# A change to a kernel

A Trainium2 kernel in Tile. Each change is traced through the code before it is run; then its result is given, and at the end why.

## The inputs

From the reference program:

~~~python
D_MODEL = 1024
BATCH = 1
SEQ = 1024
DEPTH = 1
CTX_LEN = 256
GRID_W = 64
HEAD_DIM = 64
BRANCH_WIDTH = 512
N_BRANCH = 3
A_HEADS = 8
A_KV_HEADS = 2
WINDOW = 128
B_HEADS = 8
B_KV_HEADS = 2
C_HEADS = 4
C_DK = 128
C_DV = 128
CHUNK = 64
BLOCK = 128
D_FF = 2816
CONV_W = 3
ROPE_THETA = 10000.0
AXIS_ROPE_DIM = HEAD_DIM // 2
N_MOD = 6
EPS = 1e-6
NEG_BIG = -1e30
PROJ_SIZES = (A_HEADS * HEAD_DIM, A_KV_HEADS * HEAD_DIM, A_KV_HEADS * HEAD_DIM,
              B_HEADS * HEAD_DIM, B_KV_HEADS * HEAD_DIM, B_KV_HEADS * HEAD_DIM,
              C_HEADS * C_DK, C_HEADS * C_DK, C_HEADS * C_DK, C_HEADS * C_DV, C_HEADS * C_DV,
              N_BRANCH * D_MODEL)
PROJ_WIDTH = sum(PROJ_SIZES)
kernel_name = 'hybrid_gated_swa_axial_hgrn2_dit'
_drawn_inputs = setup_inputs
def setup_inputs(seed: int = 0) -> dict:
    key = jax.random.key(seed)
    ks = jax.random.split(key, 22)
    nrm = lambda k, shape, s: jax.random.normal(k, shape, jnp.float32) * s
    L = DEPTH
    return {
        'x': nrm(ks[0], (BATCH, SEQ, D_MODEL), 1.0),
        'c': nrm(ks[1], (BATCH, D_MODEL), 1.0),
        'ctx': nrm(ks[2], (BATCH, CTX_LEN, D_MODEL), 1.0),
        'c_ctx': nrm(ks[3], (D_MODEL,), 1.0),
        'w_mod': nrm(ks[4], (L, D_MODEL, N_MOD * D_MODEL), 0.5 * D_MODEL ** -0.5),
        'b_mod': nrm(ks[5], (L, N_MOD * D_MODEL), 0.02),
        'norm_mix': 1.0 + nrm(ks[6], (L, D_MODEL), 0.05),
        'norm_ffn': 1.0 + nrm(ks[7], (L, D_MODEL), 0.05),
        'w_in': nrm(ks[8], (L, D_MODEL, PROJ_WIDTH), D_MODEL ** -0.5),
        'sink_a': nrm(ks[9], (L, A_HEADS), 0.5),
        'qn_b': 1.0 + nrm(ks[10], (L, HEAD_DIM), 0.05),
        'kn_b': 1.0 + nrm(ks[11], (L, HEAD_DIM), 0.05),
        'lb_fwd': nrm(ks[12], (L, C_HEADS * C_DK), 1.0),
        'lb_bwd': nrm(ks[13], (L, C_HEADS * C_DK), 1.0),
        'gn_c': 1.0 + nrm(ks[14], (L, C_DV), 0.05),
        'w_branch': nrm(ks[15], (L, N_BRANCH, BRANCH_WIDTH, D_MODEL), BRANCH_WIDTH ** -0.5),
        'w_out': nrm(ks[16], (L, D_MODEL, D_MODEL), D_MODEL ** -0.5),
        'w_up': nrm(ks[17], (L, D_MODEL, 2 * D_FF), D_MODEL ** -0.5),
        'w_dw': nrm(ks[18], (L, CONV_W, 2 * D_FF), CONV_W ** -0.5),
        'b_dw': nrm(ks[19], (L, 2 * D_FF), 0.02),
        'w_down': nrm(ks[20], (L, D_FF, D_MODEL), D_FF ** -0.5),
        'norm_final': 1.0 + nrm(ks[21], (D_MODEL,), 0.05),
    }
def setup_inputs(seed=0):
    import zlib
    import numpy as np
    out = dict(_drawn_inputs(seed))
    spreads = {}
    factors = {'ctx': 4.834,
     'b_mod': 2.888,
     'norm_mix': 6.753,
     'norm_ffn': 3.6,
     'sink_a': 8.0,
     'qn_b': 8.0,
     'kn_b': 8.0,
     'gn_c': 8.0,
     'b_dw': 22.115}
    for name, (base, spread) in spreads.items():
        noise = np.random.default_rng([zlib.crc32(name.encode()), seed]).standard_normal(out[name].shape)
        drawn = base * np.exp(spread * noise) if base else spread * noise
        out[name] = jnp.asarray(drawn.astype(out[name].dtype))
    for name, factor in factors.items():
        out[name] = (out[name] * factor).astype(out[name].dtype)
    return out
~~~

## The kernel

This version passes the check below. Parts that the changes do not touch are left out, as marked.

~~~python
import math
from contextlib import ExitStack
import numpy as np
import concourse.bass as bass
import concourse.tile as tile
from concourse import mybir
F32 = mybir.dt.float32
F32R = mybir.dt.float32r
U32 = mybir.dt.uint32
AF = mybir.ActivationFunctionType
ALU = mybir.AluOpType
AX = mybir.AxisListType
# ... lines 13 to 17 left out
L = 1024
LT = L // P
# ... lines 20 to 29 left out
GATES_A = 7
# ... lines 31 to 67 left out
def build(tc, ins, out):
    nc = tc.nc
    V, A, G, T, SP = nc.vector, nc.scalar, nc.gpsimd, nc.tensor, nc.sync
    with ExitStack() as top:
# ... lines 72 to 81 left out
        def cs(shape, name, dt=F32):
# ... lines 83 to 85 left out
        def mm2(name):
            return ps.tile([P, 2, 512], F32, tag="mm", name=name)
        def bank(tag, name, shape=(P, 4, P), dt=F32):
            return ps.tile(list(shape), dt, tag=tag, name=name)
        ones = cs([P, KT * 2], "ones")
        V.memset(ones, 1.0)
        mhalf = cs([P, 8], "mhalf")
        V.memset(mhalf, -0.5)
        cc = cs([P, KT, 2], "cc")
        lbr = cs([P, 8], "lbr")
        SP.dma_start(lbr, ins["lb"])
        SP.dma_start(cc, ins["cc"])
        tmpv = cs([P, KT, 2], "tmpv")
        scc = cs([P, KT, 2], "scc")
        gains = cs([P, 3, KT], "gains")
        SP.dma_start(gains, ins["gains"])
        bmod = cs([P, 48], "bmod")
# ... lines 103 to 105 left out
        gnc = cs([P, 1], "gnc")
        identr = ct([P, P], "identr", F32R)
        G.tensor_copy(identr, ident)
        mods = cs([P, 4, KT], "mods")
        af = cs([P, KT], "a_ffn")
        m01 = cs([P, KT, 2, 2], "m01")
        a01 = cs([P, KT, 2], "a01")
        lbs = cs([P, 3, 8], "lbs")
# ... lines 114 to 197 left out
        def rms_pow(r):
            V.tensor_scalar(out=r, in0=r, scalar1=1.0 / D, scalar2=EPS, op0=ALU.mult, op1=ALU.add)
            G.tensor_tensor(out=r, in0=r, in1=mhalf[:, :r.shape[1]], op=ALU.pow)
# ... lines 201 to 214 left out
        with ExitStack() as s0:
# ... lines 216 to 248 left out
            A.activation(tmpv, cc, AF.Sigmoid)
# ... lines 250 to 266 left out
            def turn(i):
                row = rows.pop(i)
# ... lines 269 to 396 left out
            def x_stats():
# ... lines 398 to 402 left out
                G.tensor_tensor(out=rl, in0=rl, in1=mhalf, op=ALU.pow)
# ... lines 404 to 419 left out
            def ctx_kv():
# ... lines 421 to 423 left out
                for br in range(2):
                    ws = [w_raw(ins["w_tm"][(br * 3 + 2) * 2 + kh], 4, 256) for kh in range(2)]
                    for tt in range(2):
                        z = bank("b", f"ckv{br}{tt}", (P, 256))
# ... lines 428 to 430 left out
                        kv = cp.tile([P, 256], F32, tag="ckvs", name=f"ckvs{br}{tt}", bufs=2)
                        if br == 0:
# ... lines 433 to 440 left out
                        SP.dma_start(kv_d[br][tt], kv)
# ... lines 442 to 446 left out
            xin.close()
            early = {("q", 0): proj("q", 0)}
            cp2 = Aligned(s0.enter_context(tc.tile_pool(name="cp2", bufs=1, reuse_waits="tile")))
            Fp = cF
            B = 1
            while B < LC:
                nb = LC // (2 * B)
                Kv = cK.rearrange("p d h (n r b) -> p d h n r b", r=2, b=B)
                Fv = Fp.rearrange("p d h (n r) -> p d h n r", r=2)
                for d in range(2):
                    K_ = Kv[:, d, :, :, d, :]
                    F_ = Fv[:, d, :, :, 1 - d, None].to_broadcast([P, CH, nb, B])
                    V.tensor_tensor(out=K_, in0=K_, in1=F_, op=ALU.mult)
                if 2 * B < LC:
                    Fn = cp2.tile([P, 2, CH, nb], F32, tag=f"cF{B}", name=f"cF{B}")
                    V.tensor_tensor(out=Fn, in0=Fv[:, :, :, :, 0], in1=Fv[:, :, :, :, 1], op=ALU.mult)
                    Fp = Fn
                B *= 2
            for h in range(CH):
                pt = bank("a", f"ckp{h}", (P, 2, 2, P))
                for d in range(2):
                    for c in range(2):
                        T.transpose(pt[:, d, c], cK[:, d, h, c * P:(c + 1) * P], ident)
                kt = cp2.tile([P, 2, 2, P], F32, tag="ckt", name=f"ckt{h}")
                A.copy(kt, pt)
                for d in range(2):
                    u = bank("b", f"cu{h}{d}", (P, P))
                    for c in range(2):
                        T.matmul(u, kt[:, d, c], cV[:, c, h], start=c == 0, stop=c == 1)
                    A.copy(st_ctx[:, h, d], u)
        def gate_unit(pool, n, i, mode, place=None, by=SP, func=None):
            w = w_unit(ins["w_cm"][U_C["gate"] + n * 8 + i], KT, P)
            for hf in range(2):
                if mode == "b":
                    z = bank("b", f"gz{n}{i}{hf}", (P, 512))
                else:
                    if hf == 0:
                        z2 = mm2(f"gz{n}{i}")
                    z = z2[:, hf]
                for k in range(KT):
                    gemm_cm(z, (w[0][:, k:k + 1], w[1][:, k:k + 1]), H, slice(hf * 512, hf * 512 + 512),
                            k0=k, first=k == 0, last=k == KT - 1)
                    if k < KT - 1:
                        yield
                if place is None or isinstance(place, tuple):
                    gs = pool.tile([P, 512], F32, name=f"gs{n}{i}{hf}",
                                   **(dict(tag=place[hf], bufs=1) if place else dict(tag="gs", bufs=2)))
                else:
                    gs = place[:, 0, hf * 512:hf * 512 + 512]
                if func is None:
                    A.copy(gs, z)
                else:
                    A.activation(gs, z, func)
                by.dma_start(gate_d[n, i][:, hf * 512:hf * 512 + 512], gs)
                yield
        def gate_units(pool, units, mode):
            for n, i in units:
                yield from gate_unit(pool, n, i, mode)
        def mod_rest(pool, js, bufs, gap=False):
            for j in js:
                acc = pool.tile([P, D], F32, tag="macc", name=f"macc{j}", bufs=1)
                for k in range(KT):
                    wm = pool.tile([P, D], F32, tag="wmr", name=f"wmr{j}{k}", bufs=bufs)
                    SP.dma_start(wm, ins["w_mod"][k * P:(k + 1) * P, (j + 2) * D:(j + 3) * D])
                    if k == 0:
                        V.tensor_scalar(out=acc, in0=wm, scalar1=scc[:, k, 0:1], scalar2=None, op0=ALU.mult)
                    else:
                        V.scalar_tensor_tensor(out=acc, in0=wm, scalar=scc[:, k, 0:1], in1=acc,
                                               op0=ALU.mult, op1=ALU.add)
                    yield
                if gap:
                    yield
                for hf in range(2):
                    pm2 = bank("a", f"pm2{j}{hf}")
                    for i in range(4):
                        T.transpose(pm2[:, i], acc[:, (hf * 4 + i) * P:(hf * 4 + i + 1) * P], ident)
                    V.reduce_sum(out=mods[:, j, hf * 4:hf * 4 + 4], in_=pm2, axis=AX.X)
                V.tensor_tensor(out=mods[:, j], in0=mods[:, j], in1=bmod[:, (j + 2) * 8:(j + 3) * 8], op=ALU.add)
                if j == 2:
                    V.scalar_tensor_tensor(out=af, in0=mods[:, 2], scalar=1.0, in1=gains[:, 1], op0=ALU.add, op1=ALU.mult)
# ... lines 527 to 533 stand in the diff
            SP.dma_start(masks, ins["hmask"])
            late = []
            for h in range(CH):
                late = hgrn_head(nc, c1, h, proj, early, mm2, bank, ident, masks, lb, oml, st_ctx, gnc, mhalf, y_d, late)
            for j, _ in enumerate(gate_unit(c1, *gates[0], "mm", c1.tile([P, 2, L], F32, tag="F1", name="g0"), G, AF.Sigmoid)):
                if late and j % 6 == 5:
                    late.pop(0)()
        stx.close()
        KQ = KT // 2
        LH = L // 2
        t1, t2 = slice(0, LH), slice(LH, L)
        def split(parts, src):
            A.copy(parts[0], src)
            V.tensor_tensor(out=parts[1], in0=src, in1=parts[0].bitcast(F32), op=ALU.subtract)
        def w_split(src, nk, ncol):
            cnt[0] += 1
            hi, lo = (wp.tile([P, 1024], F32R, tag=t, name=f"{t}{cnt[0]}", bufs=n)[:, :nk * ncol]
                      .rearrange("p (k n) -> p k n", k=nk) for t, n in (("wh", WH), ("wl", WL)))
            split((hi, lo), src)
            return hi, lo
        with ExitStack() as sp3:
            hs_ = Aligned(sp3.enter_context(tc.tile_pool(name="hs_", bufs=1, reuse_waits="tile")))
            p3 = Aligned(sp3.enter_context(tc.tile_pool(name="p3", bufs=2, side="right", reuse_waits="tile")))
            sub, add_ = ALU.subtract, ALU.add
            hb = {(a, b): [p[:, a * KQ:(a + 1) * KQ, (t1, t2)[b]] for p in H] for a in range(2) for b in range(2)}
            ht = {n: [hs_.tile([P, KQ, LH], F32R, tag=f"T{n}{p}", name=f"T{n}{p}") for p in "hl"] for n in (2, 1, 3, 4)}
            p3.tile([P, 512], F32, tag="hsq", name="hsq", bufs=1)
            p3.tile([P, 512], F32, tag="cs", name="cs0", bufs=1)
            p3.tile([P, 1024], F32, tag="s", name="s0", bufs=1)
            def ctile(nm):
                return p3.tile([P, 2, 512], F32, tag="c", name=f"c{nm}", bufs=5)
            def h_sums():
                f = {}
                def whole(a, b, k):
                    if (a, b) == (1, 1) or a == 0 and b * k != 2:
                        f[a, b, k] = ctile(f"h{a}{b}{k}")
                    else:
                        f[a, b, k] = p3.tile([P, 2, 512], F32, name=f"ch{a}{b}{k}", bufs=1,
                                             tag={(1, 2): "t12", (0, 0): "tbk", (0, 2): "tbq"}[b, k])
                    SP.dma_start(f[a, b, k], h_d[a * KQ + k:a * KQ + k + 2, :, (t1, t2)[b]].rearrange("k p t -> p k t"))
                def put(n, out, x, y, k):
                    V.tensor_tensor(out=out, in0=x, in1=y, op=sub)
                    split([p[:, k:k + 2] for p in ht[n]], out)
                for k in range(0, KQ, 2):
                    whole(0, 0, k)
                    whole(0, 1, k)
                    t = f[0, 0, k]
                    put(1, t, f[0, 1, k], t, k)
                for k in range(0, KQ, 2):
                    b, t = f[0, 1, k], f[0, 0, k]
                    whole(1, 1, k)
                    put(2, t, f[1, 1, k], t, k)
                    put(3, b, f[1, 1, k], b, k)
# ... lines 587 to 595 stand in the diff
            tabs = {}
            def table(nm):
                if nm not in tabs:
                    g = qnb if nm == "q" else knb
                    tabs[nm] = p3.tile([P, LT, 2, 2, 32], F32, tag=f"tb{nm}", name=f"tb{nm}", bufs=1)
                    for r in range(2):
                        V.tensor_tensor(out=tabs[nm][:, :, :, r], in0=cs, op=ALU.mult,
                                        in1=g[:, None, None, r * 32:(r + 1) * 32].to_broadcast([P, LT, 2, 32]))
                return tabs[nm]
            S_ORDER = ((0, 0), 1, 2, (1, 1), 3, (1, 0), 4)
            def pair(nm, W, regions, unit, drains, behind):
                def load(t, i, j):
                    ws = W(i, j)
                    n = 256 // len(ws)
                    for x, w in enumerate(ws):
                        SP.dma_start(t[:, :, x * n:(x + 1) * n], w)
                    return t
                def raw(i, j):
                    cnt[0] += 1
                    t = wp.tile([P, 1024], F32, tag="wr", name=f"wr{cnt[0]}", bufs=WR)
                    return load(t.rearrange("p (k n) -> p k n", k=KQ), i, j)
                s = p3.tile([P, 1024], F32, tag="s", name=f"s{nm}", bufs=1).rearrange("p (k n) -> p k n", k=KQ)
                def tt(out, x, y, op=sub):
                    V.tensor_tensor(out=out, in0=x, in1=y, op=op)
                    return out
                for q in range(7):
                    with tc.high_priority(offset=wprio[0] + SPRIO):
                        if q == 0:
                            src = raw(0, 0)
                        elif q == 1:
                            src = tt(load(s, 1, 0), s, raw(1, 1), add_)
                        elif q == 2:
                            src = tt(s, s, raw(0, 0))
                        elif q == 3:
                            r = raw(0, 1)
                            src = tt(r, r, s)
                        elif q == 4:
                            src = tt(s, raw(1, 1), s)
                        else:
                            src = raw(*((0, 1), (1, 1))[q - 5])
                        w = w_split(src, KQ, 256)
                    b = S_ORDER[q]
                    h = hb[b] if isinstance(b, tuple) else ht[b]
                    for x in range(len(regions(q))):
                        unit(regions(q)[x], w, h, x, q in (0, 1, 5))
                        if behind and x % (len(regions(q)) // 2) == 0:
                            behind.pop(0)()
                    drains(q)
            OUT = {0: "11", 1: "22", 2: "12", 3: "12", 4: "22", 5: "11", 6: "21"}
            def gate_group(gs):
                nm = f"g{gs[0][0]}{gs[0][1]}"
                z = [mm2(f"{nm}{x}") for x in range(2)]
                zc = []
                c = {}
                def regions(q):
                    if q == 5:
                        if not zc:
                            zc.extend(bank("ab"[x], f"{nm}c{x}", (P, 512)) for x in range(2))
                        return zc
                    z_ = z[q % 2 if q < 4 else 0]
                    return [z_[:, x] for x in range(2)]
                def unit(z, w, h, x, new):
                    on = dict(skip_group_check=True)
                    cs_ = slice(x * P, (x + 1) * P)
                    for k in range(KQ):
                        T.matmul(z, w[0][:, k, cs_], h[0][:, k], start=new and k == 0, stop=False, **on)
                        T.matmul(z, w[0][:, k, cs_], h[1][:, k], start=False, stop=False, **on)
                        T.matmul(z, w[1][:, k, cs_], h[0][:, k], start=False, stop=k == KQ - 1, **on)
                def drains(q):
                    x = OUT[q]
                    if x not in c:
                        c[x] = ctile(f"{nm}{x}")
                    z_ = z[q % 2 if q < 4 else 0]
                    if q in (0, 1, 2, 6):
                        A.copy(c[x], z_)
                    elif q == 5:
                        for y in range(2):
                            V.tensor_tensor(out=c[x][:, y], in0=zc[y], in1=c[x][:, y], op=add_)
                    else:
                        V.tensor_tensor(out=c[x], in0=z_, in1=c[x], op=add_)
                    if q >= 3:
                        n, i = gs[(int(x[0]) - 1) * 2]
                        SP.dma_start(gate_d[n, i:i + 2, :, (t1, t2)[int(x[1]) - 1]].rearrange("i p t -> p i t"), c[x])
                def W(i, j):
                    return [ins["w_cm"][U_C["gate"] + n * 8 + g].rearrange("p (k n) -> p k n", n=P)[:, j * KQ:(j + 1) * KQ]
                            for n, g in gs[2 * i:2 * i + 2]]
                pair(nm, W, regions, unit, drains, behind)
            def rope(x, nb, nh, tt, tab, nm):
                t12 = p3.tile([P, 2, nb, nh, 64], F32, tag="t12", name=f"t12{nm}", bufs=1)
                ts = slice(tt, tt + nb)
                for w in range(2):
                    if tab is None:
                        V.tensor_tensor(out=t12[:, w].rearrange("p t h (r c) -> p t (h r) c", r=2),
                                        in0=x.rearrange("p t (h c) -> p t h c", c=32),
                                        in1=cs[:, ts, w][:, :, None, :].to_broadcast([P, nb, nh * 2, 32]), op=ALU.mult)
                    else:
                        V.tensor_tensor(out=t12[:, w], in0=x.rearrange("p t (h e) -> p t h e", e=64), op=ALU.mult,
                                        in1=tab[:, ts, w].rearrange("p t r c -> p t (r c)")[:, :, None, :]
                                        .to_broadcast([P, nb, nh, 64]))
                xh = x.rearrange("p t (h e) -> p t h e", e=64)
                V.tensor_tensor(out=xh[:, :, :, 0:32], in0=t12[:, 0, :, :, 0:32], in1=t12[:, 1, :, :, 32:64], op=sub)
                V.tensor_tensor(out=xh[:, :, :, 32:64], in0=t12[:, 0, :, :, 32:64], in1=t12[:, 1, :, :, 0:32], op=add_)
            def finish(br, u, hf, c):
                nh = 4 if u < 2 else 2
                nb = 8 // nh
                def some_tiles(t):
                    nm = f"{br}{u}{hf * 4 + t}"
                    x = c[:, t:t + nb, :nh * 64]
                    if br == 1:
                        sq = p3.tile([P, nb, nh, 64], F32, tag="cs" if u < 2 and t // nb % 2 else "hsq",
                                     name=f"hsq{nm}", bufs=1)
                        A.activation(sq, x.rearrange("p t (h e) -> p t h e", e=64), AF.Square)
                        rs = p3.tile([P, nb, nh], F32, tag="hrs", name=f"hrs{nm}")
                        V.reduce_sum(out=rs, in_=sq, axis=AX.X)
                        V.tensor_scalar(out=rs, in0=rs, scalar1=1.0 / 64, scalar2=EPS, op0=ALU.mult, op1=ALU.add)
                        G.tensor_tensor(out=rs, in0=rs, in1=mhalf.rearrange("p (t h) -> p t h", t=nb), op=ALU.pow)
                        V.tensor_tensor(out=x.rearrange("p t (h e) -> p t h e", e=64),
                                        in0=x.rearrange("p t (h e) -> p t h e", e=64),
                                        in1=rs[:, :, :, None].to_broadcast([P, nb, nh, 64]), op=ALU.mult)
                    rope(x, nb, nh, hf * 4 + t, None if br == 0 else table("q" if u < 2 else "k"), nm)
                def store():
                    if u == 2:
                        SP.dma_start(kv_d[br][2 + hf * 4:6 + hf * 4].rearrange("t p n -> p t n"), c)
                    else:
                        SP.dma_start(q_d[br][hf * 4:hf * 4 + 4, :, u * 256:(u + 1) * 256].rearrange("t p n -> p t n"), c)
                behind.extend([(lambda t=t: some_tiles(t)) for t in range(0, 4, nb)] + [store])
            def tok_pair(a, b):
                nm = f"t{a[0]}{a[1]}"
                za, zb = (mm2(f"tm{nm}{x}").rearrange("p a (t n) -> p (a t) n", n=256) for x in range(2))
                zc = [None, None]
                c = {}
                def regions(q):
                    if q == 5 and zc[0] is None:
                        zc[:] = [bank("ab"[x], f"tm{nm}c{x}", (P, 2, 256)) for x in range(2)]
                    if q == 5:
                        return [zc[t // 2][:, t % 2] for t in range(4)]
                    z = (za, zb)[q % 2 if q < 4 else 0]
                    return [z[:, t] for t in range(4)]
                def unit(z, w, h, t, new):
                    wh, wl = w
                    hh_, hl_ = h
                    ts = slice(t * P, (t + 1) * P)
                    on = dict(skip_group_check=True)
                    for k in range(KQ):
                        T.matmul(z, hh_[:, k, ts], wh[:, k], start=new and k == 0 and t % 2 == 0, stop=False, **on)
                        T.matmul(z, hh_[:, k, ts], wl[:, k], start=False, stop=False, **on)
                        T.matmul(z, hl_[:, k, ts], wh[:, k], start=False, stop=k == KQ - 1, **on)
                def drains(q):
                    x = OUT[q]
                    if x not in c:
                        c[x] = ctile(f"{nm}{x}").rearrange("p a (t n) -> p (a t) n", n=256)
                    if q in (0, 1, 2, 6):
                        A.copy(c[x], (za, zb)[q % 2])
                    elif q == 5:
                        for y in range(2):
                            V.tensor_tensor(out=c[x][:, 2 * y:2 * y + 2], in0=zc[y], in1=c[x][:, 2 * y:2 * y + 2], op=add_)
                    else:
                        V.tensor_tensor(out=c[x], in0=(za, zb)[q % 2], in1=c[x], op=add_)
                    if q >= 3:
                        finish(*(a if x[0] == "1" else b), int(x[1]) - 1, c[x])
                def W(i, j):
                    br, u = (a, b)[i]
                    return [ins["w_tm"][(br * 3 + u) * 2 + j].rearrange("p (k n) -> p k n", n=256)]
                pair(nm, W, regions, unit, drains, behind)
# ... lines 760 to 771 stand in the diff
                nf = 16 * len(units)
                gen = gate_units(ap_, units, "b")
                attention(tc, nc, ap_, br, ins, kv_d[br], q_d[br], y_d, mm2, bank, ident, identr, gen, nf)
                for _ in gen:
                    raise RuntimeError("filler left")
        hpool.close()
        f2s = ExitStack()
        f2 = Aligned(f2s.enter_context(tc.tile_pool(name="f2", bufs=1, side="right", reuse_waits="tile")))
        blk = {}
        for nm in ("11", "21", "12", "22"):
            blk[nm] = tuple(f2.tile([P, KQ, LH], F32R, tag=f"B{nm}{p}", name=f"B{nm}{p}") for p in "hl")
        fps = ExitStack()
        fp = Aligned(fps.enter_context(tc.tile_pool(name="fp", bufs=1, side="right", reuse_waits="tile")))
        xm = [fp.tile([P, L], F32, tag=f"xm{k}", name=f"xm{k}") for k in range(KT)]
        def half(i, hf):
            return tuple(t[:, i % KQ] for t in blk["12"[i // KQ] + "12"[hf]])
        with ExitStack() as sm:
            mp = Aligned(sm.enter_context(tc.tile_pool(name="mp", bufs=2, reuse_waits="tile")))
            mq = Aligned(sm.enter_context(tc.tile_pool(name="mq", bufs=1, reuse_waits="tile")))
            merge_up(tc, nc, mp, ins, gate_d, y_d, xm, half, w_unit, gemm_cm, mm2, mod_rest(mq, (0, 1), 1, True))
        pcs = top.enter_context(ExitStack())
        pc = Aligned(pcs.enter_context(tc.tile_pool(name="pc", bufs=1, reuse_waits="tile")))
        cw = pc.tile([P, 2 * FT, 4], F32, tag="cw", name="cw")
        SP.dma_start(cw, ins["conv"])
        ffs = ExitStack()
        ff = Aligned(ffs.enter_context(tc.tile_pool(name="ff", bufs=2, reuse_waits="tile")))
        def sumsq(pool, parts, src, i, name, n, NPOOL, eng=G):
            first = i in (0, NPOOL, KT - 1)
            sq = pool.tile([P, n], F32, tag="ss" if first and i < KT - 1 else "sq", name=f"ss{name}{i}",
                           bufs=3 if first and i < KT - 1 else 2)
            A.activation(sq, src, AF.Square)
            if first:
                parts.append(sq)
            else:
                e, q = (eng, parts[0]) if i < NPOOL else (V, parts[1])
                e.tensor_tensor(out=q, in0=q, in1=sq, op=ALU.add)
        def h_tile(k, hf, rp):
            t = xm[k][:, hf * LH:(hf + 1) * LH]
            bi = mods[:, 1, k:k + 1]
            finish_h(t, rp, af[:, k:k + 1], bi, *half(k, hf))
            A.activation(t, t, AF.Identity, bias=bi)
        def wo_half(hf, rp0=None):
            cols = slice(hf * LH, hf * LH + LH)
            ss = []
            for i in range(KT):
                w = w_unit(ins["w_out"][i], KT, P)
                z = bank("b", f"wo{hf}{i}", (P, 512))
                for k2 in range(2):
                    gemm_cm(z, [p[:, k2 * KQ:(k2 + 1) * KQ] for p in w], blk["12"[k2] + "12"[hf]], slice(0, LH),
                            first=k2 == 0, last=k2 == 1)
                xr = ff.tile([P, 512], F32, tag="o", name=f"xr{hf}{i}", bufs=6)
                SP.dma_start(xr, ins["xT"][i * P:(i + 1) * P, cols])
                V.scalar_tensor_tensor(out=xm[i][:, cols], in0=z, scalar=mods[:, 0, i:i + 1], in1=xr,
                                       op0=ALU.mult, op1=ALU.add)
                if i > 0:
                    SP.dma_start(xm_d[hf, i - 1], xm[i - 1][:, cols])
                sumsq(ff, ss, xm[i][:, cols], i, f"m{hf}", 512, 4)
                next(mr)
                if i == KT - 1:
                    next(mr)
                if rp0 is not None:
                    h_tile(i, 0, rp0)
            SP.dma_start(xm_d[hf, KT - 1], xm[KT - 1][:, cols])
            return rms_row(ff, ss, 512, f"m{hf}", "a")
        mr = mod_rest(ff, (2, 3), 2)
        rp = wo_half(1, wo_half(0))
        ffs.close()
        tss = ExitStack()
        tp = Aligned(tss.enter_context(tc.tile_pool(name="tp", bufs=1, reuse_waits="tile")))
        for nm in ("T3", "T1", "T2"):
            blk[nm] = tuple(tp.tile([P, KQ, LH], F32R, tag=f"{nm}{p}", name=f"{nm}{p}") for p in "hl")
        P1 = [None]
        pend = []
        def act_out(f, cc_):
            us = []
            for s in (1, 0):
                c_ = s * FT + f
                u = pc.tile([P, L], F32, tag="c", name=f"u{f}{s}", bufs=NC)
                o = 0
                for z in cc_[s]:
                    n = z.shape[-1]
# ... lines 853 to 870 left out
        def act_store():
            f, a_ = pend.pop(0)
# ... lines 873 to 933 left out
        def w_sums(f, W, ra, rg):
            p1 = P1[0]
            with tc.high_priority(offset=wprio[0]):
# ... lines 937 to 939 left out
                G.tensor_tensor(out=s12[:, 0], in0=rg[:, 0], in1=rg[:, 1], op=ALU.add)
                G.tensor_tensor(out=s12[:, 1], in0=s12[:, 0], in1=ra[:, 0], op=sub)
# ... lines 942 to 945 left out
                G.tensor_tensor(out=s34[:, 0], in0=ra[:, 0], in1=rg[:, 0], op=sub)
                G.tensor_tensor(out=s34[:, 1], in0=ra[:, 1], in1=s12[:, 1], op=sub)
                for nm, src in (("S3", s34[:, 0]), ("22", rg[:, 1]), ("S4", s34[:, 1])):
                    W[nm] = tuple(p1.tile([P, KQ * P], F32R, tag=f"v{p}", name=f"v{p}{nm}_{f}", bufs=5) for p in "hl")
# ... lines 950 to 963 left out
        def up_rest(f, z, w):
# ... lines 965 to 985 left out
            G.tensor_tensor(out=cg[:, t2], in0=p7, in1=p5, op=ALU.add)
# ... lines 987 to 1012 left out
        def stream(b, q, u):
            return fetch(pc.tile([P, 2, LH], F32, tag="c", name=f"b{b}_{q}_{u}", bufs=NC)[:, :nks[u]], b, u)
        def less(out, a, b):
            V.tensor_tensor(out=out, in0=a, in1=b, op=ALU.subtract)
        def act(q, u):
            t = pa.tile([P, 2, 2, LH], F32R, tag=f"ac{(q * UN + u) % NRING}", name=f"ac{q}_{u}")
# ... lines 1019 to 1081 left out
        after = ((0, 0, 0), (1, 4, 0), (1, 0, 0), (1, 0, 1), (1, 4, 1), (0, 0, 1))
        def final(nm, r, xt, o, n):
# ... lines 1084 to 1086 left out
            for k2 in range(4):
                for k in (2 * k2, 2 * k2 + 1):
# ... lines 1089 to 1092 left out
                    else:
                        A.activation(x_, x_, AF.Copy, scale=gk)
                        G.tensor_tensor(out=x_, in0=x_, in1=rs_, op=ALU.mult)
# ... lines 1096 to 1102 left out
        for q in range(6):
# ... lines 1104 to 1112 left out
            for u in range(UN):
# ... lines 1114 to 1121 left out
                if u >= 2 and q < 4:
                    tb, i = xload.pop(0)
# ... lines 1124 to 1177 left out
def forget(nc, pool, z, F, K, bounds, n, nm, tag=None):
# ... lines 1179 to 1181 left out
    nc.scalar.activation(s, z, AF.Sigmoid, scale=-1.0)
    nc.scalar.activation(F, z, AF.Sigmoid)
# ... lines 1184 to 1186 left out
def head_rms(nc, pool, z, nh, nm, mhalf):
    sq = pool.tile([P, 4, 64], F32, tag="hsq", name=f"hsq{nm}", bufs=2)
# ... lines 1189 to 1195 left out
def hgrn_head(nc, cp, h, proj, early, mm2, bank, ident, masks, lb, oml, st_ctx, gnc, mhalf, y_d, late):
    V, A, G, T, SP = nc.vector, nc.scalar, nc.gpsimd, nc.tensor, nc.sync
    def tl(shape, tag, bufs=1, dt=F32):
        return cp.tile(shape, dt, tag=tag, name=f"{tag}_{h}", bufs=bufs)
    def z_of(nm):
        return early.pop((nm, h)) if (nm, h) in early else proj(nm, h)
# ... lines 1202 to 1204 left out
    A.activation(sg, z, AF.Sigmoid)
# ... lines 1206 to 1208 left out
    for d, nm in ((0, "f"), (1, "b")):
# ... lines 1210 to 1212 left out
        if late:
            late.pop(0)()
# ... lines 1215 to 1228 left out
    A.activation(cg, z, AF.Sigmoid)
# ... lines 1230 to 1233 left out
    for lev in range(-1, 7):
        KC = cp.tile([P, L], F32, tag="KC", name=f"KC{h}_{lev}", bufs=2)
# ... lines 1236 to 1248 left out
        if lev < 6:
            pt = bank("a", f"sc{h}_{lev}", (P, LT, HB))
# ... lines 1251 to 1258 left out
        else:
            pt = bank("a", f"sc{h}_{lev}", (P, LT, HB))
# ... lines 1261 to 1266 left out
            for r in range(2):
                sl = slice(r * HB, (r + 1) * HB)
                A.copy(S[sl, :, (1 - r) * HB:(2 - r) * HB], pt[sl])
                G.tensor_copy(S[sl, :, sl], S64[sl])
# ... lines 1271 to 1286 left out
    for d in range(2):
        for g in (range(2) if d == 0 else (1, 0)):
            cs = [c for c in range(g * 4, g * 4 + 4) if c != (LT - 1 if d == 0 else 0)]
            pt = bank("b", f"kp{h}{d}{g}")
            for c in cs:
                T.transpose(pt[:, c - g * 4], KS[:, d, c * P:(c + 1) * P], ident)
            kt = cp.tile([P, 4, P], F32, tag="kt", name=f"kt{h}{d}{g}", bufs=2)
            a, b = cs[0] - g * 4, cs[-1] - g * 4 + 1
            A.copy(kt[:, a:b], pt[:, a:b])
            u = bank("b", f"u{h}{d}{g}")
            for c in cs:
                T.matmul(u[:, c - g * 4], kt[:, c - g * 4], Vt[:, c], start=True, stop=True)
            for c in (cs if d == 0 else cs[::-1]):
# ... lines 1300 to 1302 left out
    def norm(g, pt):
# ... lines 1304 to 1309 left out
        G.tensor_tensor(out=rs, in0=rs, in1=mhalf[:, :4], op=ALU.pow)
        V.tensor_tensor(out=yo, in0=pt, in1=rs[:, :, None].to_broadcast([P, 4, P]), op=ALU.mult)
        def turn():
# ... lines 1313 to 1318 left out
            (G if h == CH - 1 else SP).dma_start(y_d[2, h][:, sl], ys)
# ... lines 1320 to 1331 left out
def some(gen, n):
    for _ in range(n):
# ... lines 1334 to 1350 left out
def attention(tc, nc, ap_, br, ins, kv_d, q_d, y_d, mm2, bank, ident, identr, fill_gen, fill_steps):
    V, A, G, T, SP = nc.vector, nc.scalar, nc.gpsimd, nc.tensor, nc.sync
    def tl(shape, tag, nm, bufs=2, dt=F32):
        return ap_.tile(shape, dt, tag=tag, name=f"{tag}{br}_{nm}", bufs=bufs)
# ... lines 1355 to 1358 left out
    if br == 0:
# ... lines 1360 to 1365 left out
    def prep(k0):
# ... lines 1367 to 1373 left out
        for part, dst in ((0, KH), (1, KL)):
# ... lines 1375 to 1383 left out
            pt = bank("a", f"kt{br}{k0}{part}", (P, 2, 2, P), F32R)
# ... lines 1385 to 1389 left out
    def qprep(it):
# ... lines 1391 to 1397 left out
        pq = bank("a", f"pq{br}{it}", (P, 4, P), F32R)
# ... lines 1399 to 1403 left out
    def scores(it):
        tt, g = divmod(it, 2)
        QT = QTs.pop(it)
        if br == 0:
            yield from softmax_window(nc, tl, mm2, tt, g, f"{it}_", QT, KH, KL, band, snk, nsnk, res)
        else:
            yield from softmax_global(nc, tl, mm2, g, f"{it}_", QT, KH, KL, res, rs)
    def values(it, PT, kts):
        tt, g = divmod(it, 2)
        Rs = None
        po = bank("b", f"po{br}{it}", (P, 4, P))
# ... lines 1415 to 1419 left out
        for n, kt in enumerate(kts):
            if it in rs and n == 2:
                r = rs.pop(it)
                pr = bank("a", f"pr{br}{it}", (P, 2, P))
# ... lines 1424 to 1427 left out
            pp = bank("a", f"pp{br}{it}{kt}")
# ... lines 1429 to 1436 left out
            if len(prev) > PV_LAG:
                pv(*prev.pop(0))
# ... lines 1439 to 1451 left out
        (G if br and it >= n_it - 2 else SP).dma_start(y_d[br].rearrange("k p t -> p k t")[:, 2 * g:2 * g + 2, tt * P:(tt + 1) * P], yT)
# ... lines 1453 to 1463 left out
    weave((lead(), 10 + br), (some(fill_gen, FILL0), FILL0))
    fill_steps -= FILL0
    man = ExitStack()
    if MAN[br]:
        man.enter_context(tc.manual_schedule(engines={mybir.EngineType.PE}))
    for it in range(n_it):
        PT, kts = res.pop(it)
        if it + 2 < n_it:
            qprep(it + 2)
        a, b = (min(fill_steps, int(fill_steps * i / (n_it - SKEW[br]))) for i in (it, it + 1))
        weave((scores(it + 1), S_LEN * (4 + br)) if it + 1 < n_it else (None, 0),
# ... lines 1475 to 1477 left out
def softmax_window(nc, tl, mm2, tt, g, nm, QT, KH, KL, band, snk, nsnk, res):
    V, A, G, T = nc.vector, nc.scalar, nc.gpsimd, nc.tensor
# ... lines 1480 to 1487 left out
    for h in range(4):
# ... lines 1489 to 1501 left out
        if h % NB == NB - 1:
# ... lines 1503 to 1508 left out
            for j in range(h - NB + 1, h + 1):
                G.tensor_scalar(out=Ps[j][:, :nk], in0=Ps[j][:, :nk], scalar1=sm[:, j:j + 1], scalar2=1.0,
# ... lines 1511 to 1513 left out
def softmax_global(nc, tl, mm2, g, nm, QT, KH, KL, res, rs):
    V, A, G, T = nc.vector, nc.scalar, nc.gpsimd, nc.tensor
    it = int(nm.split("_")[0])
# ... lines 1517 to 1546 left out
    G.tensor_copy(rb, r[:, :, None].to_broadcast([P, 4, 64]))
# ... lines 1548 to 1551 left out
def merge_up(tc, nc, mp, ins, gate_d, y_d, mg, half, w_unit, gemm_cm, mm2, mr):
    V, A, G, T, SP = nc.vector, nc.scalar, nc.gpsimd, nc.tensor, nc.sync
    for j, n in enumerate((2, 0, 1)):
# ... lines 1555 to 1564 left out
        for i2 in range(4):
            w = w_unit(ins["w_branch"][n * 4 + i2], 4, 256)
            for i1 in range(2):
                i = i2 * 2 + i1
                z = mm2(f"br{n}{i}")
# ... lines 1570 to 1580 left out
                if not lead:
                    A.activation(s, s, AF.Sigmoid)
# ... lines 1583 to 1600 left out
def prepare(inputs):
# ... lines 1602 to 1642 left out
    bl, br = np.where(k >= q, z, -1e30), np.where(k <= q, z, -1e30)
    r["band"] = np.concatenate([z, z, bl, z, br, z, z, z, br], 1).astype(f)
# ... lines 1645 to 1648 left out
    cs = np.stack([np.cos(ang), np.sin(ang)], 1).astype(f)
    r["rope"] = np.ascontiguousarray(cs.reshape(LT, P, 2, 32).transpose(1, 0, 2, 3))
# ... lines 1651 to 1663 left out
~~~

## The check

Each version is built for the chip and then run in the instruction-level simulator with its race detector on. The run must end, and the outputs must be finite and agree with the reference within bounds. A version can fail by a data race, a semaphore race, a deadlock, NaN or inf, wrong values, a read of memory that it has not written, or a refusal by the build. The simulator fills memory that was never written with NaN and refuses most reads of bytes that still belong to an earlier tile. Tile gives a tile its slot at its first write; tiles of one tag take their slots in the order in which the code first writes them, while other ready work may be reordered; a deadlock over slots is found when the kernel is built. The race detector takes semaphore waits and drains, with what follows from them, as order. Queue order serves between TensorE's matmuls and transposes, except in the row-tile case below; on another engine it does not order a compute instruction's write after an earlier compute instruction's read, whatever the distance. It also counts as data races, when nothing orders them, two engines on one PSUM bank and 32-partition quadrant, reads included; two matmuls from different row tiles of one tiling mode into one bank and quadrant; and two Pool instructions in which different Q7 cores both read or both write the same 16 partitions, the cores being counted from each operand's start partition. A wait on an engine's compute instruction covers its earlier compute instructions. Most reads of SBUF or PSUM bytes last written under another tensor's name are refused, padding included.

## Change 1, to the kernel above

~~~diff
--- before.py
+++ after.py
@@ -527,7 +527,6 @@
                 yield
         wprio[0] = WPRIO
         gates = [(n, i) for n in (2, 0, 1) for i in range(KT)]
-        gates.insert(2, gates.pop())
         with ExitStack() as sc:
             c1 = Aligned(sc.enter_context(tc.tile_pool(name="c1", bufs=1, side="right", reuse_waits="tile")))
             masks = c1.tile([P, NMASK, HB], U32, tag="masks", name="masks")
@@ -587,9 +586,8 @@
                 for k in range(0, KQ, 2):
                     whole(1, 0, k)
                     put(4, f[0, 0, k], f[1, 0, k], f[0, 0, k], k)
-            for x in (1, 2):
-                for _ in gate_unit(p3, *gates[x], "mm", ("hsq", "cs"), G, AF.Sigmoid if x == 1 else None):
-                    pass
+            for _ in gate_unit(p3, *gates[1], "mm", ("hsq", "cs"), G, AF.Sigmoid):
+                pass
             h_sums()
             cs = p3.tile([P, LT, 2, 32], F32, tag="cs", name="cs", bufs=1)
             SP.dma_start(cs, ins["rope"])
@@ -760,12 +758,12 @@
             behind = []
             tok_pair((0, 2), (1, 2))
             tok_pair((0, 0), (0, 1))
-            gate_group(gates[3:7])
+            gate_group(gates[2:6])
             tok_pair((1, 0), (1, 1))
-            gate_group(gates[7:11])
+            gate_group(gates[6:10])
             while behind:
                 behind.pop(0)()
-        n0 = 11 + GATES_A
+        n0 = 10 + GATES_A
         for br, units in ((0, gates[11:n0]), (1, gates[n0:])):
             with ExitStack() as sa:
                 ap_ = Aligned(sa.enter_context(tc.tile_pool(name=f"at{br}", bufs=2, side="right", reuse_waits="tile")))
~~~

### Trace

1. The hunks in order.
 - Hunk 1: `gates.insert(2, gates.pop())` goes, so the order of the 24 (n, i) pairs changes.
 - Hunk 2: the loop `for x in (1, 2)` over `gate_unit(p3, ...)` becomes one call with `gates[1]`. It touches tags `hsq` and `cs`, one `mm` PSUM tile, the weight ring and one `gate_d` row.
 - Hunk 3: `gate_group(gates[3:7])` becomes `gates[2:6]`, and `gates[7:11]` becomes `gates[6:10]`.
 - Hunk 3 also turns `n0 = 11 + GATES_A` into `n0 = 10 + GATES_A`. The context line `gates[11:n0]` stays.

2. The list before. The comprehension over n in (2, 0, 1) and i in 0..7 gives 24 pairs, and the pop moves (1,7) to index 2. Indices 0, 1, 2 are (2,0), (2,1), (1,7); 3..8 are (2,2)..(2,7); 9..16 are (0,0)..(0,7); 17..23 are (1,0)..(1,6). Consumers: 0 in `c1`, 1 and 2 in `p3`, 3..6 and 7..10 in the groups, 11..17 in branch 0, 18..23 in branch 1. All 24 are covered.

3. The list after. Indices 0..7 are (2,0)..(2,7), 8..15 are (0,0)..(0,7), and 16..23 are (1,0)..(1,7).

4. Hunk 2: are the sigmoid choices still right? `gates[0]` is (2,0) and `gates[1]` is (2,1) in both versions, and both are stored with `AF.Sigmoid`. The removed call stored (1,7) raw. Afterwards (1,7) is produced by `gate_units`, whose `func` defaults to None, so it is still raw. This agrees with the `if not lead:` sigmoid in `merge_up`.

5. Hunk 2: do the slots still work? `hsq` and `cs` are first written by `gs2{i}0` and `gs2{i}1` (512 fp32 each). After that `cs` is taken by the rope tile, P x 8 x 2 x 32, also 512 fp32. One fewer tile passes through each `bufs=1` tag, and every remaining tile has a store that ends its use. No release depended on the removed trip, and no space is added.

6. Hunk 3: are the groups well formed? `gates[2:6]` is (2,2)..(2,5), and `gates[6:10]` is (2,6), (2,7), (0,0), (0,1). In `drains`, `n, i = gs[(int(x[0]) - 1) * 2]` stores `gate_d[n, i:i + 2]`. For the second group, x[0]="1" gives (2,6), rows 6 and 7; x[0]="2" gives (0,0), rows 0 and 1. Both are adjacent pairs of one n. The values are the same as before, and `W` takes two entries per i and stays in range.

7. Attention fill. `n0` = 10 + 7 = 17. Branch 0 gets `gates[11:17]` = (0,3)..(0,7), (1,0), six units. Branch 1 gets `gates[17:]` = (1,1)..(1,7), seven units. Does the filler run out exactly? A unit yields 7 times in the k loop and once after the store, for two halves, so 16. `nf` is 96 and 112, matching the generators. The `min(fill_steps, int(...))` share reaches the full count at the end, so `RuntimeError("filler left")` is not reached on the printed lines.

8. Coverage of indices 0..23: 0, 1, 2..5, 6..9, 11..16, 17..23. Index 10 is absent: the second group stops before 10, and branch 0 begins at 11. `gates[10]` is (0,2). Does another line write `gate_d[0, 2]`? The printed writers are `by.dma_start(gate_d[n, i]...)` in `gate_unit` and the pair store in `drains`. The pair stores cover (2,2)..(2,7), (0,0) and (0,1). The `gate_unit` calls cover (2,0), (2,1), (0,3)..(0,7) and (1,0)..(1,7). No printed writer reaches (0,2).

9. Is (0,2) read? `merge_up` receives `gate_d` and runs `for j, n in enumerate((2, 0, 1))`, with `i2` in 0..3, `i1` in 0..1 and `i = i2 * 2 + i1`, so n=0, i=2 occurs at i2=1, i1=0. The exact gate load is left out, but the tile `s` goes through `A.activation(s, s, AF.Sigmoid)` for each branch product. A full gate of 128 x 1024 fp32 for that product therefore comes from DRAM bytes that nothing in this run wrote. Those bytes are filled with NaN, and a sigmoid passes NaN on (the Trainium skill's ScalarE page gives special results per function, NaN to NaN for exp only). If the read itself were tolerated, the mixed rows, and through `w_out` all outputs, would become NaN.

10. Weighing. Slots, filler counts, pair stores and sigmoid modes all close. The dropped index 10 is certain on every schedule, since it comes from the slice bounds. The forecast is a failure at the read of `gate_d[0, 2]`, memory never written; a report as NaN is the near alternative.

Verdict before the run: it reads memory that it has not written, or goes out of bounds (chance of passing: 3 in 100).

### Result

The version produced NaN or inf.

~~~text
NonfiniteError: gate_d_103 has 131072 nan elements, 100%
~~~

## Trying a fix

Step 8 found this fault: index 10, (0,2), has no writer. The 131072 NaN elements of gate_d_103 are one 128 x 1024 row, unwritten at 100%, as step 9 predicted. Branch 0's slice must start at 10, where the second group ends.

~~~diff
--- before.py
+++ after.py
@@ -765,5 +765,5 @@
                 behind.pop(0)()
         n0 = 10 + GATES_A
-        for br, units in ((0, gates[11:n0]), (1, gates[n0:])):
+        for br, units in ((0, gates[10:n0]), (1, gates[n0:])):
             with ExitStack() as sa:
                 ap_ = Aligned(sa.enter_context(tc.tile_pool(name=f"at{br}", bufs=2, side="right", reuse_waits="tile")))
~~~

Branch 0 now takes gates[10:17], seven units as GATES_A says, and branch 1 takes gates[17:24], so all 24 pairs have a writer. Each fill count is 16 x 7 = 112 and matches its generator. Branch 1 carries one unit more than in the passing kernel, through the same bufs=2 tag, so no space is added. What remains is a slot or ordering fault in left-out attention lines, hidden by the NaN; that is unlikely. Chance of passing: 90 in 100.

The patched version passed the check.

The run confirms that `gates[10:n0]` closes the gap and that both branches' seven units fit their fill counts. It was not run on a chip. The patch cures the fault: (0,2) is now written, no order is added, and no hunk of the change is given up. The three hunks passed only together, so none is proven alone. The printed lines show no other slice to mend. Of the faults that the try left open, a slot deadlock could not have been hidden by the NaN, since it is found when the kernel is built.

## Why change 1 failed

The deciding rule comes from the code, where every pair of `gates` must be consumed at least once, and from the check's NaN fill. Before the change the slices met at 11: `gates[7:11]`, then `gates[11:n0]`. A chip would be harmed too: the code writes no gate for (0,2), so leftover DRAM contents would be used as gate values. The failing version was not run on one.

The trace in hindsight. The predicted form of failure was not the one reported. Step 8 decided it. Step 10 put first "a failure at the read of `gate_d[0, 2]`, memory never written"; the run reported NaN, which it named as the near alternative. Step 5 says "every remaining tile has a store that ends its use"; the rope tile `cs` has none and is read by `table` and `rope`. Step 9 says the sigmoid runs "for each branch product"; it stands under `if not lead:`. Step 9 rested on the left-out load, step 4 on the left-out line that sets `lead`, and step 7's filler share on partly left-out lines. The failing version was built and simulated, so neither `RuntimeError("filler left")`, which the Python code raises while the kernel is built, nor a slot deadlock stopped it; the patched version, which keeps both groups and `n0`, passed with seven units in each branch.

To carry over. When a work list is reordered and its consumers' slices are shifted, write out every index range, including those on unchanged context lines, and check that together they leave no index out.
